# A change to a kernel

A Trainium2 kernel in Tile. Each change is traced through the code before it is run; then its result is given, and at the end why.

## The inputs

From the reference program:

~~~python
D_MODEL = 1024
BATCH = 1
SEQ = 512
DEPTH = 2
CTX_LEN = 256
GRID_W = 64
D_FF = 2816
N_MOD = 9
EPS = 1e-6
ROPE_BASE = 10000.0
Q_BLOCK = 128
MLA_HEADS = 8
MLA_NOPE = 64
MLA_ROPE = 32
MLA_V = 64
MLA_Q_LORA = 384
MLA_KV_LORA = 256
CONV_CH = 512
CONV_WIDTH = 31
HEAD_DIM = 64
GQA_HEADS = 8
GQA_KV_HEADS = 2
NA_HEADS = 8
WIN_H = 8
WIN_W = 16
EVEN_KV_COLS = MLA_KV_LORA + MLA_ROPE
EVEN_CONV_OFF = EVEN_KV_COLS + MLA_Q_LORA
EVEN_COLS = EVEN_CONV_OFF + 2 * CONV_CH
GQA_KV_W = GQA_KV_HEADS * HEAD_DIM
GQA_Q_W = GQA_HEADS * HEAD_DIM
NA_W = NA_HEADS * HEAD_DIM
ODD_KV_COLS = 2 * GQA_KV_W + 2 * NA_W
ODD_COLS = ODD_KV_COLS + GQA_Q_W + NA_W
MIX_OUT = MLA_HEADS * MLA_V + CONV_CH
kernel_name = "hybrid_conv_mla_gqa_natten_dit_block"
_drawn_inputs = setup_inputs
def setup_inputs(seed: int = 0) -> dict:
    key = jax.random.key(seed)
    k_x, k_c, k_ctx, k_cc, k_layers = jax.random.split(key, 5)
    inputs = {
        "x": jax.random.normal(k_x, (BATCH, SEQ, D_MODEL), jnp.float32),
        "c": jax.random.normal(k_c, (BATCH, D_MODEL), jnp.float32),
        "ctx": jax.random.normal(k_ctx, (BATCH, CTX_LEN, D_MODEL), jnp.float32),
        "c_ctx": jax.random.normal(k_cc, (D_MODEL,), jnp.float32),
    }
    layer_keys = jax.random.split(k_layers, DEPTH)
    for i in range(DEPTH):
        inputs.update(_layer_params(layer_keys[i], i))
    return inputs
def setup_inputs(seed=0):
    import zlib
    import numpy as np
    out = dict(_drawn_inputs(seed))
    spreads = {}
    factors = {'ctx': 3.265,
     'l0_mod_b': 3.49,
     'l0_ffn1_norm': 8.0,
     'l0_mix_norm': 8.0,
     'l0_mla_q_norm': 8.0,
     'l0_mla_w_uq': 3.418,
     'l0_mla_kv_norm': 8.0,
     'l0_mla_q_gain': 8.0,
     'l0_mla_k_gain': 8.0,
     'l0_conv_glu_b': 29.136,
     'l0_conv_dw_b': 30.141,
     'l0_conv_ln_g': 41.557,
     'l0_conv_ln_b': 38.529,
     'l0_ffn2_norm': 8.0,
     'l1_mod_b': 4.047,
     'l1_ffn1_norm': 8.0,
     'l1_mix_norm': 8.0,
     'l1_gqa_q_gain': 26.163,
     'l1_gqa_k_gain': 8.0,
     'l1_na_q_gain': 8.0,
     'l1_na_k_gain': 8.0,
     'l1_na_rpb': 57.869,
     'l1_ffn2_norm': 31.92}
    for name, (base, spread) in spreads.items():
        noise = np.random.default_rng([zlib.crc32(name.encode()), seed]).standard_normal(out[name].shape)
        drawn = base * np.exp(spread * noise) if base else spread * noise
        out[name] = __import__('jax').numpy.asarray(drawn.astype(out[name].dtype))
    for name, factor in factors.items():
        out[name] = (out[name] * factor).astype(out[name].dtype)
    return out
~~~

## The kernel

This version passes the check below. Parts that the changes do not touch are left out, as marked.

~~~python
from contextlib import ExitStack
import numpy as np
import concourse.bass as bass
import concourse.tile as tile
from concourse import mybir
F32 = mybir.dt.float32
F32R = mybir.dt.float32r
I32 = mybir.dt.int32
AF = mybir.ActivationFunctionType
ALU = mybir.AluOpType
AX = mybir.AxisListType
D = 1024
DFF = 2816
NF = DFF // 128
NL = 512
NC = 256
NT = NL + NC
EPS = 1e-6
CHUNKS = (8, 7, 7)
AREA = 1544
AREA_A = 1536
AREA_D = 1626
AREA_E = 1566
YW = NL + NC + 45
CW = NL + NC + 15
C1 = NL + 15
MLA_SCALE = 96.0 ** -0.5
HD_SCALE = 64.0 ** -0.5
NEG = -1.0e30
LNREG = ((0, 512, 0), (512, 768, C1))
PEC = (1, 3)
LN0 = 4
HI_ACT = True
LO_LATER = True
CONVHI = "pool"
KORD = (0, 1, 2, 5, 3, 4, 7, 6)
OSP = (38, 41, 44)
QNP = (0, 0, 0)
Q3 = 0
QN_E = lambda nc: nc.vector
PRE = ()
PRE1 = ()
NKE = lambda nc: nc.vector
OORD = (0, 1, 4, 2, 5, 3, 6, 7)
OSP1 = ((6, 4), (6, 7), (7, 2))
GS = 0
GT = 5
QTV = True
ROPE_E = lambda nc, i: nc.vector
LR, LT, LV = 2, 4, 7
ORD = "SLTXRHMUVB"
HD = 0
NLATE = 3
D0 = 4
RBD = 5
RBW = 1
EVQ = ((1, 3), (1, 2, 3, 4, 5), (1, 3))
NS0 = (0, 0, 1, 1)
EVB = (1, 1)
NQA = ()
RAWD = (0, 5)
BA = 1
SPLIT = (1, 1, 2, 4)
QUART = (3, 4, 6, 7)
QUART6 = (2, 4, 5, 6)
_COLS = {}
def _cols():
    if _COLS:
        return _COLS
    off = 0
    for name, n in (
        ("modb0", 72), ("modb1", 72), ("nrm0", 24), ("nrm1", 24), ("sel", 8),
        ("kvg", 2), ("qg", 3), ("gq96", 1), ("gk96", 1), ("glub", 8), ("dw", 124), ("dwb", 4),
        ("lng", 4), ("lnb", 4), ("gkr", 32), ("gqr", 32),
        ("gqq", 64), ("gqk", 64),
        ("ident", 128),
    ):
        _COLS[name] = (off, n)
        off += n
    _COLS["_n"] = (off, 0)
    return _COLS
class Kern:
    def __init__(self, tc, es, ins, out, dbg=None):
        self.tc = tc
        self.PTs, self.po = [], None
        self.pre = []
        self.cb = None
        self.HA = "D"
        self.nc = tc.nc
        self.I = ins
        self.out = out
        self.dbg = dbg or {}
        self.uid = 0
        self.pdn = 0
        pool = lambda n, b, **k: es.enter_context(tc.tile_pool(name=n, bufs=b, **k))
        const = pool("const", 1)
        self.wr = pool("wr", 2)
        self.mr = pool("mr", 2)
        self.ws = pool("ws", 3)
        self.tmp = pool("tmp", 8)
        self.cbp = pool("cbp", 1)
        self.st = pool("st", 8)
        self.sts = pool("sts", 24)
        self.psa = pool("psa", 2, space=bass.MemoryType.PSUM)
        self.psb = pool("psb", 1, space=bass.MemoryType.PSUM)
        self.pss = pool("pss", 2, space=bass.MemoryType.PSUM)
        nc = self.nc
        cols = _cols()
        self.sT = self.cbt()[:, 0:256].rearrange("p (k n) -> p k n", n=32)
        nc.sync.dma_start(self.sT, ins["cT"])
        nc.scalar.activation(self.sT, self.sT, AF.Silu)
        self.small = const.tile([128, cols["_n"][0]], F32, name="small")
        nc.scalar.dma_start(self.small, ins["small"])
        self.sl = pool("sl", 1)
        self.rb = const.tile([128, NT], F32, name="rb")
        self.acc = const.tile([128, NT], F32, name="acc")
        self.mod = [const.tile([128, 72, 2], F32, name=f"mod{i}") for i in range(2)]
        self.xs4 = const.tile([128, 32], F32, name="xs4")
        self.am = const.tile([128, 8, 2], F32, name="am")
        self.hg = const.tile([128, 8, 2], F32, name="hg")
        self.ones = const.tile([128, 128], F32, name="ones")
        nc.vector.memset(self.ones, 1.0)
        self.epst = const.tile([128, 1], F32, name="epst")
        nc.vector.memset(self.epst, EPS)
        self.identr = const.tile([128, 128], F32R, name="identr")
        nc.vector.tensor_copy(self.identr, self.col("ident"))
        self.gcomb = const.tile([128, 1], F32, name="gcomb")
        self.nagq = const.tile([128, 64], F32, name="nagq")
        self.evflip = 0
    def col(self, name):
        o, n = _cols()[name]
        return self.small[:, o:o + n]
    def nm(self, p):
        self.uid += 1
        return f"{p}{self.uid}"
    def area(self, tag):
        w = AREA_D if tag in ("D0", "D1") else AREA_E if tag[0] == "D" else AREA_A if tag[0] in "AE" else AREA
        return self.sl.tile([128, w], F32, name=self.nm(tag + "_"), tag=tag)
    def rows(self, tags, w, n=8, per=2):
        if isinstance(tags, str):
            tags = [tags + str(i) for i in range(4)]
        ts = [self.area(t) for t in tags[:(n + per - 1) // per]]
        return [ts[i // per][:, (i % per) * w:(i % per + 1) * w] for i in range(n)]
    def t768(self):
        return self.tmp.tile([128, CW + 1], F32, name=self.nm("t"), tag="t")[:, :NT]
    def cbt(self):
        return self.cbp.tile([128, 2048], F32, name=self.nm("cb"), tag="cb")
    def mt(self):
        return self.mr.tile([128, 1024], F32, name=self.nm("m"), tag="m")
    def stat(self, n):
        if n <= 8:
            return self.sts.tile([128, 8], F32, name=self.nm("sm"), tag="sm")[:, :n]
        return self.st.tile([128, 48], F32, name=self.nm("st"), tag="st")[:, :n]
    def pda(self):
        return self.psa.tile([128, 1024], F32, name=self.nm("pa"), tag="pa")
    def pdb(self):
        return self.psb.tile([128, 1024], F32, name=self.nm("pb"), tag="pb")
    def pd(self):
        self.pdn += 1
        return self.pdb() if self.pdn % 3 == 0 else self.pda()
    def p1(self):
        return self.pss.tile([128, 512], F32, name=self.nm("p1"), tag="p1")
    def mm(self, out, l, r, st, sp):
        self.nc.tensor.matmul(out, l.bitcast(F32R), r.bitcast(F32R), start=st, stop=sp)
    def mmf(self, out, l, r, st, sp):
        self.nc.tensor.matmul(out, l, r, start=st, stop=sp)
    def tt(self, o, a, b, op, e=None):
        (e or self.nc.vector).tensor_tensor(o, a, b, op=op)
    def stt(self, o, a, s, b, op0, op1):
        self.nc.vector.scalar_tensor_tensor(o, a, s, b, op0=op0, op1=op1)
    def raw(self, src, n):
        r = self.wr.tile([128, 1024], F32, name=self.nm("r"), tag="r")[:, :n]
        self.nc.sync.dma_start(r, src)
        return r
    def unit(self, src, n, pin=lambda i: i, r=None):
        r = self.raw(src, n) if r is None else r
        hi = self.ws.tile([128, 1024], F32R, name=self.nm("wh"), tag="wh")[:, :n]
        lo = self.ws.tile([128, 1024], F32R, name=self.nm("wl"), tag="wl")[:, :n]
        pin(self.nc.scalar.copy(hi, r))
        pin(self.nc.vector.tensor_tensor(lo, r, hi.bitcast(F32), op=ALU.subtract))
        return hi, lo
    def pcopy(self, o, a, s=1.0):
        self.nc.gpsimd.tensor_scalar(o, a, s, 1.0, op0=ALU.mult, op1=ALU.mult)
    def evac(self, o, a):
        self.evflip ^= 1
        if self.evflip:
            self.nc.scalar.copy(o, a)
        else:
            self.nc.vector.tensor_copy(o, a)
    def split(self, hi, lo, src, he="act"):
        hr = hi.bitcast(F32R)
        if he == "act":
            self.nc.scalar.copy(hr, src)
        elif he == "pool":
            self.pcopy(hr, src)
        else:
            self.nc.vector.tensor_copy(hr, src)
        self.tt(lo.bitcast(F32R), src, hi, ALU.subtract)
    def rstd(self, ss, n, inv_n, mul=None, pin=lambda i: i, bits=False):
        nc = self.nc
        v = self.stat(n)
        s = self.stat(n)
        r = self.stat(n)
        t = self.stat(n)
        if isinstance(inv_n, float):
            inv_n = [(lambda a: a, inv_n)]
        for sl, iv in inv_n:
            pin(nc.vector.tensor_scalar(sl(v), sl(ss), iv, EPS, op0=ALU.mult, op1=ALU.add))
        if bits:
            pin(nc.vector.tensor_scalar(s.bitcast(I32), v.bitcast(I32), 1, None, op0=ALU.logical_shift_right))
            pin(nc.vector.tensor_scalar(r.bitcast(I32), s.bitcast(I32), -1.0, float(0x5f3759df), op0=ALU.mult, op1=ALU.add))
        else:
            pin(nc.scalar.activation(s, v, AF.Sqrt))
            pin(nc.vector.reciprocal(r, s))
        for _ in range(3 if bits else 1):
            pin(nc.vector.scalar_tensor_tensor(t, r, -0.5, v, op0=ALU.mult, op1=ALU.mult))
            pin(nc.vector.tensor_tensor(t, t, r, op=ALU.mult))
            pin(nc.vector.scalar_tensor_tensor(r, t, 1.5, r, op0=ALU.add, op1=ALU.mult))
        if mul is not None:
            pin(nc.vector.tensor_scalar(r, r, mul, None, op0=ALU.mult))
        return r
    def rb_from_acc(self, inv_n, nt, t0=0):
        for f in self.rb_steps(inv_n, nt, lambda i: i, self.t768, t0):
            f()
# ... lines 225 to 229 left out
        def f0():
            c["ps"] = self.p1()
            for t in range(k):
                ts = slice(t0 + t * 128, t0 + (t + 1) * 128)
                pin(nc.tensor.matmul(c["ps"][:, t:t + 1], self.acc[:, ts], self.ones[:, 0:1], start=True, stop=True))
        def f1():
            r = self.rstd(c["ps"][:, :k], k, inv_n, None, pin, True)
            c["dg"] = buf()[:, :nt]
            pin(nc.vector.tensor_tensor(c["dg"].rearrange("p (t n) -> p t n", n=128), self.col("ident").unsqueeze(1).broadcast_to((128, k, 128)),
                                        r.unsqueeze(2).broadcast_to((128, k, 128)), op=ALU.mult))
        def f2(a, b):
            c[a] = self.p1()[:, 0:b - a]
            pin(nc.tensor.matmul(c[a], self.ones, c["dg"][:, a:b], start=True, stop=True))
        def f3(a, b):
            pin(nc.scalar.copy(self.rb[:, t0 + a:t0 + b], c[a]))
# ... lines 245 to 249 left out
    def mod_unit(self, both=False):
# ... lines 251 to 255 left out
        if both and k % 2:
            u = self.wr.tile([128, 1024], F32, name=self.nm("r"), tag="r")
        else:
            u = self.mr.tile([128, 1024], F32, name=self.nm("m"), tag="m")
        nc.sync.dma_start(u, self.I[f"modw{L}"][k * 128:(k + 1) * 128, m * 1024:(m + 1) * 1024])
        for c in range(4):
            nc.tensor.matmul(self.mps[32 * c:32 * c + 32, 0:256], self.sT[:, k, :], u[:, c * 256:(c + 1) * 256],
                             start=(k == 0), stop=(k == 7), tile_position=(0, 32 * c))
        self.mk += 1
        if self.mk < 8:
# ... lines 266 to 277 left out
    def mod_dve(self):
# ... lines 279 to 288 left out
        for v in range(nv):
            o = u
            if v < nv - 1:
                o = self.tmp.tile([128, CW + 1], F32, name=self.nm("t"), tag="t")[:, :512].bitcast(mybir.dt.bfloat16)
# ... lines 293 to 300 left out
    def mv(self, L, m):
        return 1 if L == 1 and m > 4 else 2
    def bg(self):
        if self.mq:
            self.mod_dve()
    def need(self, L, m):
        while (L, m) in self.mq:
            self.mod_dve()
    def set_am(self, L, j, m):
        g = self.col(f"nrm{L}")[:, j * 8:(j + 1) * 8].unsqueeze(2).broadcast_to((128, 8, 2))
        nv = self.mv(L, m)
        self.stt(self.am[:, :, :nv], self.mod[L][:, m * 8:(m + 1) * 8, :nv], 1.0, g[:, :, :nv], ALU.add, ALU.mult)
    def segs(self, lat_only):
        return ((0, NL, 0),) if lat_only else ((0, NL, 0), (NL, NT, 1))
    def sq_acc(self, d, b, a=0, pin=lambda i: i):
        x = self.xv[d][:, a:b]
        acc = self.acc[:, a:b]
        if d == 0:
            pin(self.nc.scalar.activation(acc, x, AF.Square))
        else:
            t = self.t768()[:, :b - a]
            pin(self.nc.scalar.activation(t, x, AF.Square))
            self.tt(acc, acc, t, ALU.add, self.nc.gpsimd)
# ... lines 324 to 333 left out
    def prep_rows(self, lat_only):
        W = 514 if lat_only else 770
        self.xh = self.rows("B", W)
        self.xl = self.rows("C", W)
    def prep_shift(self, L, m, lat_only):
        W = 514 if lat_only else 770
        sh = self.mod[L][:, m * 8:(m + 1) * 8, :]
        for d in range(8):
            sd = sh[:, d, 0:1].broadcast_to((128, 2)) if lat_only else sh[:, d, :]
            self.split(self.xh[d][:, W - 2:W], self.xl[d][:, W - 2:W], sd, "dve")
    def shift_cols(self, L, m):
        xs = self.xs4.rearrange("p (k s v) -> p k s v", k=8, s=2)
        self.split(xs[:, :, 0, :], xs[:, :, 1, :], self.mod[L][:, m * 8:(m + 1) * 8, :], "dve")
    def ffn(self, win, wout, lat_only, after, mid=None, late=None, fill=(), raws=(), split=None):
        nc = self.nc
        nt = NL if lat_only else NT
        W = nt + 2
# ... lines 351 to 360 left out
        off = 0
        d0 = 8 if split is None else D0
        if lat_only:
            v2 = lambda p: p.rearrange("p (b n) -> p b n", b=2)[:, :, :256]
# ... lines 365 to 395 left out
        def shifts():
            late[2]()
            for u, (wh, wl) in kept:
                for k in range(8):
                    ks = slice(k * 128, (k + 1) * 128)
                    self.mm(pt[u][:, 768:772], wh[:, ks], xs[:, k], k == 0, False)
                    self.mm(pt[u][:, 768:770], wl[:, ks], xs[:, k, 0:2], False, k == 7)
# ... lines 403 to 462 left out
    def set_hg(self, L, m, f):
        nv = self.mv(L, m)
        self.nc.vector.tensor_scalar(self.hg[:, :, :nv], self.mod[L][:, m * 8:(m + 1) * 8, :nv], f, None, op0=ALU.mult)
    def mix_rows(self):
        self.hh = self.rows("B", NT)
        self.hl = self.rows("C", NT)
# ... lines 469 to 478 left out
    def sweep(self, src, off, N, kper, tiles, first=None, mid=None):
        nd = (len(tiles) + 1) // 2
        pds = [self.pd() for _ in range(nd)]
        pt = [pds[i // 2][:, (i % 2) * 512:(i % 2) * 512 + N] for i in range(len(tiles))]
        kept = []
        def part(k, kn, w, ts_):
            wh, wl = w
            for kk in range(kn):
                ws = slice(kk * N, (kk + 1) * N)
                for t in ts_:
                    ts = slice(t * 128, (t + 1) * 128)
                    for j, (h, w) in enumerate(((self.hh, wh), (self.hl, wh), (self.hh, wl))):
                        self.mm(pt[t], h[k + kk][:, ts], w[:, ws], k + kk == 0 and j == 0, k + kk == 7 and j == 2)
        for k in range(0, 8, kper):
            kn = min(kper, 8 - k)
            kept.append((k, kn, self.unit(src[:, off + k * N:off + (k + kn) * N], kn * N)))
            part(*kept[-1], tiles[:first])
            if mid and k + kn == 4:
                mid()
        if first is not None:
            for a in kept:
                part(*a, tiles[first:])
        return pt
    def up_tile(self, ps, hi, lo, t, ws, c0, N):
        n = len(ws)
        ts = slice(t * 128, (t + 1) * 128)
        for k in range(n):
            wh, wl = ws[k]
            for j, (h, w) in enumerate(((hi, wh), (lo, wh), (hi, wl))):
                self.mm(ps[:, :N], h[k][:, ts], w[:, c0:c0 + N], k == 0 and j == 0, k == n - 1 and j == 2)
    def pin(self, ins):
        self.tc.keep_in_program_order(ins)
    def flow(self, items, wo, pre):
        nc = self.nc
        pin = self.pin
        st = {}
        later = []
        bias = {}
        put = []
        N = len(items)
        for i in range(N + LV):
            for o in ORD:
                if o == "B" and i + BA < N or o == "S" and i == 0:
                    for b in range(0 if o == "S" else i + BA, i + BA + (o == "B")):
                        if b not in bias:
                            bias[b] = items[b][4]() if len(items[b]) > 4 else None
                if o == "S" and i < N:
                    S, n = items[i][:2]
                    ps = S()
                elif o == "T" and LT <= i < N + LT:
                    P, _, m = st[i - LT]
                    pt = self.pdb()
                    for k in range(m // 128):
                        ks = slice(k * 128, (k + 1) * 128)
                        pin(nc.tensor.transpose(pt[:, ks], P[:, ks], self.col("ident")))
                    PT = self.t768()
                    pin(nc.scalar.copy(PT[:, :m], pt[:, :m]))
                    st[i - LT] = PT
                elif o == "R" and LR <= i < N + LR:
                    P, sm, m = st[i - LR]
                    ri = self.stat(1)
                    pin(nc.vector.reciprocal(ri, sm))
                    pin(nc.gpsimd.tensor_scalar(P[:, :m], P[:, :m], ri, 1.0, op0=ALU.mult, op1=ALU.mult))
                elif o == "M" and i < N:
                    if bias[i] is not None:
                        pin(nc.vector.tensor_tensor(ps[:, 0:256], ps[:, 0:256], bias.pop(i), op=ALU.add))
                    nm = self.stat(1)
                    pin(nc.vector.tensor_reduce(nm, ps[:, :n], axis=AX.X, op=ALU.max, negate=True))
                    P = self.t768()
                    sm = self.stat(1)
                    pin(nc.scalar.activation(P[:, :n], ps[:, :n], AF.Exp, bias=nm, accum_out=sm))
                    st[i] = (P, sm, n)
                elif o == "V" and i >= LV:
                    put.append(items[i - LV][2](st.pop(i - LV)))
                elif o == "H":
                    while len(put) > HD:
                        f = put.pop(0)
                        if f:
                            f()
                elif o == "L":
                    for f in later:
                        f()
                    later = []
                elif o == "U" and i in pre:
                    self.pre.append(self.unit(wo[len(self.pre)], 1024, pin))
                elif o == "X" and i < N:
                    later += [r for r in [f() for f in items[i][3]] if r]
        for f in later + put:
            if f:
                f()
    def pair_values(self, PT, second, col, v0, v1):
        self.PTs.append(PT)
        if not second:
            return
        if self.po is None:
            self.po = self.p1()
        n = len(v0)
        for kt in range(n):
            for i, v in enumerate((v0[kt], v1[kt])):
                self.pin(self.nc.tensor.matmul(self.po[i * 64:(i + 1) * 64, col:col + 128], v,
                                               self.PTs[i][:, kt * 128:(kt + 1) * 128], start=(kt == 0),
                                               stop=(kt == n - 1), tile_position=(0, i * 64)))
        self.PTs = []
    def put_heads(self, o, h, a, b, last):
        po = self.po[:, a:b]
        if last:
            self.po = None
        return lambda: self.put(o, h, po)
    def put(self, o, h, po):
        r = slice((h % 2) * 64, (h % 2) * 64 + 64)
        n = o.shape[-1] // 256
        ov = o.rearrange("p (a b n) -> p a b n", b=2, n=128)
        pv = po.rearrange("p (a n) -> p a n", a=n)
        self.pin(self.nc.vector.tensor_copy(ov[r, :, 0, :], pv[0:64]))
        self.pin(self.nc.vector.tensor_copy(ov[r, :, 1, :], pv[64:128]))
    def rope_tables(self, gname, cname, n, h):
        T = self.t768()[:, :4 * n * h].rearrange("p (i t j) -> p i t j", i=4, t=n)
        g = self.col(gname)
        tb = self.t768()[:, :2 * n * h]
        self.nc.sync.dma_start(tb, self.I[cname])
        cs, sn = (tb[:, i * n * h:(i + 1) * n * h].rearrange("p (t j) -> p t j", t=n) for i in range(2))
        g1 = g[:, :h].unsqueeze(1).broadcast_to((128, n, h))
        g2 = g[:, h:2 * h].unsqueeze(1).broadcast_to((128, n, h))
        for i, (a, b) in enumerate(((g1, cs), (g2, sn), (g1, sn), (g2, cs))):
            self.tt(T[:, i, :, :], b, a, ALU.mult)
        return T
    def conv_unit(self, c):
        nc = self.nc
        pp = []
        for gu in range(2):
            wh, wl = self.unit(self.I["wconv"][c * 2 + gu], 1024)
            p = self.pd()
            pp.append(p)
            for k in range(8):
                ks = slice(k * 128, (k + 1) * 128)
                for i, (w, x) in enumerate(((wh, self.hh), (wh, self.hl), (wl, self.hh))):
                    for a, b in ((0, 512), (512, 768)):
                        self.mm(p[:, a:b], w[:, ks], x[k][:, a:b], k == 0 and i == 0, k == 7 and i == 2)
        sg = self.t768()
        gb = self.col("glub")
        nc.scalar.activation(sg, pp[1][:, :768], AF.Sigmoid, bias=gb[:, 4 + c:5 + c])
        yl = self.yb[c][:, 15:527].rearrange("p (r w) -> p w r", r=8)
        self.stt(yl, pp[0][:, 0:512].rearrange("p (w r) -> p w r", r=8), gb[:, c:c + 1],
                 sg[:, 0:512].rearrange("p (w r) -> p w r", r=8), ALU.add, ALU.mult)
        self.stt(self.yb[c][:, 15 + C1:15 + C1 + NC], pp[0][:, 512:768], gb[:, c:c + 1], sg[:, 512:768], ALU.add, ALU.mult)
    def conv_fan(self, c, Y):
        nc = self.nc
        y = self.yb[c]
        n = CW + 28
        for s in range(4):
            for g in range(4):
                m = min(n, YW - s)
                e = (nc.sync, nc.scalar)[(s + g) % 2]
                e.dma_start(Y[g][32 * s:32 * s + 32, 0:m], y[32 * g:32 * g + 32, s:s + m])
    def conv_mm(self, c, Y):
        nc = self.nc
        wd = self.mt()
        nc.sync.dma_start(wd, self.I["wdw"][PEC.index(c)])
        p = self.pd()
        for j in range(8):
            for a, b, o in LNREG:
                for g in range(4):
                    nc.tensor.matmul(p[32 * g:32 * g + 32, a:b], wd[:, j * 128 + 32 * g:j * 128 + 32 * g + 32],
                                     Y[g][:, o + 4 * j:o + 4 * j + b - a], start=j == 0, stop=j == 7, tile_position=(0, 32 * g))
        for a, b, o in LNREG:
            nc.scalar.activation(self.cv[c][:, o:o + b - a], p[:, a:b], AF.Identity, bias=self.col("dwb")[:, c:c + 1])
    def conv_taps(self, c, lo, hi, pin=lambda i: i):
        nc = self.nc
        y = self.yb[c]
        cv = self.cv[c]
        dw = self.col("dw")[:, c * 31:(c + 1) * 31]
        for w in range(lo, hi):
            yw = y[:, w:w + CW]
            if w == 0:
                pin(nc.scalar.activation(cv, yw, AF.Identity, bias=self.col("dwb")[:, c:c + 1], scale=dw[:, 0:1]))
            else:
                pin(nc.vector.scalar_tensor_tensor(cv, yw, dw[:, w:w + 1], cv, op0=ALU.mult, op1=ALU.add))
    def conv_ln(self):
        nc = self.nc
        pin = self.pin
        cv = self.cv
        def centre(c):
            for a, b, o in LNREG:
                y = cv[c][:, o:o + b - a]
                pin(nc.vector.tensor_tensor(y, y, self.rb[:, a:b], op=ALU.add))
        def sq(c):
            t = self.acc if c == 0 else self.mt()
            for a, b, o in LNREG:
                pin(nc.scalar.activation(t[:, a:b], cv[c][:, o:o + b - a], AF.Square))
            if c:
                pin(nc.gpsimd.tensor_tensor(self.acc, self.acc, t[:, :NT], op=ALU.add))
        def scale(c):
            for a, b, o in LNREG:
                y = cv[c][:, o:o + b - a]
                pin(nc.vector.tensor_tensor(y, y, self.rb[:, a:b], op=ALU.mult))
        rb = self.rb_steps(1.0 / 512, NT, pin, self.mt)
        mm = lambda i: (rb[i](), rb[i + 1])[1]
        no = lambda: None
        st = [lambda c=c: (lambda: centre(c)) for c in range(4)]
        st += [f for c in range(4) for f in (lambda c=c: sq(c), no)]
        st += [no, lambda: mm(0), no, no, lambda: mm(2), no, lambda: mm(4), no]
        st += [lambda c=c: scale(c) for c in range(4)]
        return st
    def conv_act(self):
        nc = self.nc
        ops = []
        for c0, th, tl in ((0, "E0", "E1"), (2, "D2", "D3")):
            ss = []
            for c in (c0, c0 + 1):
                z = self.cv[c]
                s = self.t768()
                g = self.col("lng")[:, c:c + 1]
                bb = self.col("lnb")[:, c:c + 1]
                nc.scalar.activation(s[:, 0:512].rearrange("p (w r) -> p r w", r=8),
                                     z[:, 0:512].rearrange("p (r w) -> p r w", r=8), AF.Silu, bias=bb, scale=g)
                nc.scalar.activation(s[:, 512:768], z[:, C1:C1 + 256], AF.Silu, bias=bb, scale=g)
                ss.append(s)
            hi = self.rows([th], NT, 2)
            lo = self.rows([tl], NT, 2)
            for i in range(2):
                self.split(hi[i], lo[i], ss[i], CONVHI)
                ops.append((hi[i], lo[i]))
        return ops
    def even_mixer(self):
        nc = self.nc
        self.yb = self.rows(["D0", "D1"], YW, 4)
        self.cv = self.rows(["D2", "D3"], CW, 4)
        E0, E1, E2 = (self.area(n) for n in ("E0", "E1", "E2"))
        natB = [E0[:, 384 * t:384 * (t + 1)] for t in range(4)] + [E1[:, 384 * t:384 * (t + 1)] for t in range(2)]
        natA = [E1[:, 768 + 256 * t:1024 + 256 * t] for t in range(3)] + [E2[:, 256 * t:256 * (t + 1)] for t in range(3)]
        kr = E2[:, 768:960].rearrange("p (t n) -> p t n", t=6)
        Y = [self.area(n)[:, :CW + 28] for n in ("A0", "A1", "A2", "A3")]
        for a in Y:
            nc.gpsimd.memset(a[96:128, CW + 27:CW + 28], 0.0)
        for c in range(4):
            for a, b in ((0, 15), (527, 542), (YW - 15, YW)):
                nc.vector.memset(self.yb[c][:, a:b], 0.0)
        self.tt(self.gcomb[:, :], self.col("gq96"), self.col("gk96"), ALU.mult)
        pt = self.sweep(self.I["wA"], 0, 288, 3, range(6), 4)
        sA = self.stat(12)
        for t in range(6):
            nc.vector.tensor_copy(natA[t], pt[t][:, 0:256])
            nc.vector.tensor_copy(kr[:, t, :], pt[t][:, 256:288])
            junk = self.t768()
            nc.scalar.activation(junk[:, :256], pt[t][:, 0:256], AF.Square, accum_out=sA[:, 2 * t:2 * t + 1])
            nc.scalar.activation(junk[:, 256:288], pt[t][:, 256:288], AF.Square, accum_out=sA[:, 2 * t + 1:2 * t + 2])
        v2 = lambda a, i: a.rearrange("p (t i) -> p t i", i=2)[:, :, i]
        rA = self.rstd(sA, 12, [(lambda a: v2(a, 0), 1.0 / 256), (lambda a: v2(a, 1), 1.0 / 32)])
        for t in range(6):
            self.pcopy(natA[t], natA[t], rA[:, 2 * t:2 * t + 1])
        self.conv_unit(0)
        self.conv_unit(1)
        self.conv_fan(1, Y)
        self.conv_unit(2)
        self.conv_mm(1, Y)
        self.conv_unit(3)
        self.conv_fan(3, Y)
        pt = self.sweep(self.I["wB"], 0, 384, 2, range(6))
        sB = self.stat(6)
        for t in range(6):
            (nc.scalar.copy if EVB[0] else nc.vector.tensor_copy)(natB[t], pt[t])
            junk = self.t768()
            nc.scalar.activation(junk[:, :384], pt[t], AF.Square, accum_out=sB[:, t:t + 1])
        rB = self.rstd(sB, 6, 1.0 / 384)
        for t in range(6):
            nc.scalar.activation(natB[t], natB[t], AF.Copy, scale=rB[:, t:t + 1])
        self.conv_mm(3, Y)
        X = self.cbt()
        self.cb = None
        E3 = self.area("E3")
        wk = []
        for k, (hi, lo) in enumerate(((X[:, 0:1024], X[:, 1024:2048]), (E3[:, 0:1024], self.mt()))):
            r = self.raw(self.I["wukv"][k], 1024)
            self.split(hi, lo, r)
            wk.append((hi, lo))
        cq6 = self.rows("B", NT, 6)
        ck4 = self.rows(["B3", "C3"], NT, 4)
        ckh, ckl = ck4[:2], ck4[2:]
        cqh, cql = cq6[:3], cq6[3:]
        def lora_t(nat, hi, lo, n, gn):
            for k in range(n):
                p = self.pd()
                for t in range(6):
                    nc.tensor.transpose(p[:, t * 128:(t + 1) * 128], nat[t][:, k * 128:(k + 1) * 128], self.col("ident"))
                g = self.col(gn)[:, k:k + 1]
                nc.scalar.activation(hi[k].bitcast(F32R), p[:, :768], AF.Copy, scale=g)
                self.stt(lo[k].bitcast(F32R), p[:, :768], g, hi[k], ALU.mult, ALU.subtract)
        lora_t(natA, ckh, ckl, 2, "kvg")
        lora_t(natB, cqh, cql, 3, "qg")
        hv = lambda a: a.rearrange("p (h e) -> p h e", e=96)
        Ka = [self.area(n)[:, 0:1536] for n in ("A0", "A1", "A2")]
        K = [hv(a[:, i * 768:(i + 1) * 768]) for a in Ka for i in range(2)]
        h8 = lambda a: a.rearrange("p (h e) -> p h e", h=8)
        self.tt(kr, kr, v2(rA, 1).unsqueeze(2).broadcast_to((128, 6, 32)), ALU.mult)
        gk = self.col("gkr")
        self.tt(kr[:, 4:6, :], kr[:, 4:6, :], gk.unsqueeze(1).broadcast_to((128, 2, 32)), ALU.mult)
        T = self.rope_tables("gkr", "ropem", 4, 16)
        tm = [self.t768()[:, 0:64].rearrange("p (t j) -> p t j", t=4) for _ in range(4)]
        x1, x2 = kr[:, 0:4, 0:16], kr[:, 0:4, 16:32]
        for i, x in enumerate((x1, x2, x1, x2)):
            self.tt(tm[i], x, T[:, i, :, :], ALU.mult)
        self.tt(x1, tm[0], tm[1], ALU.subtract)
        self.tt(x2, tm[2], tm[3], ALU.add)
        for t in range(6):
            self.evac(K[t][:, :, 64:96], kr[:, t, :].unsqueeze(1).broadcast_to((128, 8, 32)))
        Qa = [self.area(n)[:, 0:1536] for n in ("E0", "E1", "C2")]
        Q = [hv(a[:, i * 768:(i + 1) * 768]) for a in Qa for i in range(2)]
        ws = [self.unit(self.I["wuq"][k], 768) for k in range(3)]
        T = self.rope_tables("gqr", "ropem", 4, 16)
        gq = self.col("gqr")
        for u in range(3):
            qp = Qa[u].rearrange("p (t h e) -> p t h e", t=2, e=96)
            qn, qr = qp[:, :, :, 0:64], qp[:, :, :, 64:96]
            sQ = self.stat(32)
            for i in range(2):
                t = u * 2 + i
                p = self.pda()
                self.up_tile(p, cqh, cql, t, ws, 0, 512)
                self.up_tile(p[:, 512:768], cqh, cql, t, ws, 512, 256)
                nc.scalar.copy(Q[t][:, :, 0:64], h8(p[:, 0:512]))
                nc.scalar.copy(Q[t][:, :, 64:96], h8(p[:, 512:768]))
                sq = self.t768()
                nc.scalar.activation(sq, p[:, 0:768], AF.Square)
                nc.vector.tensor_reduce(sQ[:, i * 8:i * 8 + 8], h8(sq[:, 0:512]), axis=AX.X, op=ALU.add)
                nc.vector.tensor_reduce(sQ[:, 16 + i * 8:24 + i * 8], h8(sq[:, 512:768]), axis=AX.X, op=ALU.add)
            rQ = self.rstd(sQ, 32, [(lambda a: a[:, 0:16], 1.0 / 64), (lambda a: a[:, 16:32], 1.0 / 32)], MLA_SCALE)
            rv = lambda a, n: a.rearrange("p (t h) -> p t h", t=2).unsqueeze(3).broadcast_to((128, 2, 8, n))
            self.tt(qr, qr, rv(rQ[:, 16:32], 32), ALU.mult)
            if u == 2:
                self.tt(qr, qr, gq.unsqueeze(1).unsqueeze(1).broadcast_to((128, 2, 8, 32)), ALU.mult)
                self.tt(qn, qn, rv(rQ[:, 0:16], 64), ALU.mult, nc.gpsimd if QNP[u] else None)
                continue
            tm = [self.t768()[:, 0:512].rearrange("p (t h s j) -> p t h s j", t=2, h=8, s=2) for _ in range(2)]
            for i in range(2):
                for s_ in range(2):
                    self.tt(tm[i][:, :, :, s_, :], qr[:, :, :, s_ * 16:s_ * 16 + 16],
                            T[:, 2 * i + s_, 2 * u:2 * u + 2, :].unsqueeze(2).broadcast_to((128, 2, 8, 16)), ALU.mult, ROPE_E(nc, i))
            self.tt(qr[:, :, :, 0:16], tm[0][:, :, :, 0, :], tm[0][:, :, :, 1, :], ALU.subtract)
            self.tt(qr[:, :, :, 16:32], tm[1][:, :, :, 0, :], tm[1][:, :, :, 1, :], ALU.add)
            self.tt(qn, qn, rv(rQ[:, 0:16], 64), ALU.mult, nc.gpsimd if QNP[u] else None)
        V = self.rows("C", 512, 6, 3)
        Kp = [a.rearrange("p (t h e) -> p t h e", t=2, e=96) for a in Ka]
        for t in range(6):
            i = t % 2
            p = self.pd()
            self.up_tile(p, ckh, ckl, t, wk, 0, 512)
            self.up_tile(p[:, 512:1024], ckh, ckl, t, wk, 512, 512)
            (nc.scalar.copy if EVB[1] else nc.vector.tensor_copy)(K[t][:, :, 0:64], h8(p[:, 0:512]))
            nc.scalar.copy(V[t], p[:, 512:1024])
            sq = self.t768()
            nc.scalar.activation(sq[:, 0:512], p[:, 0:512], AF.Square)
            if i == 0:
                sK = self.stat(16)
            nc.vector.tensor_reduce(sK[:, i * 8:i * 8 + 8], h8(sq[:, 0:512]), axis=AX.X, op=ALU.add)
            if i:
                rK = self.rstd(sK, 16, 1.0 / 64)
                kn = Kp[t // 2][:, :, :, 0:64]
                self.tt(kn, kn, rK.rearrange("p (t h) -> p t h", t=2).unsqueeze(3).broadcast_to((128, 2, 8, 64)), ALU.mult, QN_E(nc))
        for c in (0, 2):
            self.conv_taps(c, 0, 31)
        bufs = [self.rows(t, NT, 4) for t in (["B0", "B1"], ["B3", "C3"], ["E2", "E3"])]
        def quarter(h, j, pin=self.pin):
            kth, ktl, qth, qtl = (b[0:96, :] for b in bufs[h % 3])
            p = (self.p1() if pin == self.pin else self.pd())[0:96, 0:384]
            nat, hi, lo = (K, kth, ktl) if j < 2 else (Q, qth, qtl)
            t0 = (j % 2) * 3
            cs = slice(t0 * 128, t0 * 128 + 384)
            hi, lo = hi[:, cs], lo[:, cs]
            for t in range(3):
                pin(nc.tensor.transpose(p[:, t * 128:(t + 1) * 128], nat[t0 + t][:, h, :], self.col("ident")))
            g = self.gcomb[0:96, :] if j < 2 else self.ones[0:96, 0:1]
            if HI_ACT:
                pin(nc.scalar.activation(hi.bitcast(F32R), p, AF.Copy, scale=g))
            else:
                pin(nc.vector.tensor_scalar(hi.bitcast(F32R), p, g, None, op0=ALU.mult))
            f = lambda: pin(nc.vector.scalar_tensor_tensor(lo.bitcast(F32R), p, g, hi, op0=ALU.mult, op1=ALU.subtract))
            if pin == self.pin and LO_LATER:
                return f
            f()
        mu = self.pd()
        for a, b, o in LNREG:
            for c in range(4):
                nc.tensor.matmul(mu[:, a:b], self.ones, self.cv[c][:, o:o + b - a], start=c == 0, stop=c == 3)
        nc.scalar.activation(self.rb, mu[:, 0:NT], AF.Copy, scale=-1.0 / 512)
        for j in (2, 3, 0, 1):
            quarter(0, j, lambda i: i)
        ln = self.conv_ln()
        O = self.rows(["B2", "A3"], NT, 4)
        done = {}
        def osplit(j, pin=lambda i: i):
            if j < 2:
                if 0 not in orow:
                    orow[0] = self.rows(["E2", "E3"], NT, 4)
                hi, lo = orow[0][j], orow[0][2 + j]
            else:
                hi, lo = self.rows([("D0", "D1")[j - 2]], NT, 2)
            pin(nc.scalar.copy(hi.bitcast(F32R), O[j]))
            pin(nc.vector.tensor_tensor(lo.bitcast(F32R), O[j], hi, op=ALU.subtract))
            return hi, lo
        orow = {}
        def mk(h, t):
            gs, n = (((0, 512, 0), (512, 768, 512)), 768) if t < 4 else (((512, 768, 0),), 256)
            kt0, nk = (0, 6) if t < 4 else (4, 2)
            def S():
                kth, ktl, qth, qtl = (b[0:96, :] for b in bufs[h % 3])
                ts = slice(t * 128, (t + 1) * 128)
                s = self.pda()
                for j, (q, k) in enumerate(((qth, kth), (qtl, kth), (qth, ktl))):
                    for a, b, o in gs:
                        self.pin(nc.tensor.matmul(s[:, o:o + b - a], q[:, ts].bitcast(F32R), k[:, a:b].bitcast(F32R),
                                                  start=j == 0, stop=j == 2))
                return s
            def V_(PT):
                vs = [V[kt0 + kt][:, h * 64:(h + 1) * 64] for kt in range(nk)]
                self.pair_values(PT, t % 2, (t // 2) * 128, vs, vs)
                if t == 5:
                    return self.put_heads(O[h // 2], h, 0, 384, True)
            ex = []
            if Q3 and h == 0 and t == 0:
                ex.append(lambda: quarter(0, 3))
            if 1 <= t <= 4 and h < 7:
                ex.append(lambda: quarter(h + 1, t - 1))
            if h * 6 + t in OSP:
                ex.append(lambda: done.update({OSP.index(h * 6 + t): osplit(OSP.index(h * 6 + t), self.pin)}))
            if h * 6 + t >= LN0 and ln:
                ex.append(ln.pop(0))
            return S, n, V_, ex
        self.flow([mk(h, t) for h in range(8) for t in range(6)], self.I["wo0"], PRE)
        for f in ln:
            f = f()
            if f:
                f()
        ops = [osplit(j) if j not in done else done[j] for j in range(4)]
        return ops + self.conv_act()
    def rope_q(self, x, T, nh):
        tm = [self.t768()[:, 0:nh * 32].rearrange("p (h j) -> p h j", h=nh) for _ in range(4)]
        x1, x2 = x[:, :, 0:32], x[:, :, 32:64]
        e = (self.nc.vector, self.nc.gpsimd, self.nc.vector, self.nc.gpsimd)
        for i, y in enumerate((x1, x2, x1, x2)):
            self.tt(tm[i], y, T[i].unsqueeze(1).broadcast_to((128, nh, 32)), ALU.mult, e[i])
        self.tt(x1, tm[0], tm[1], ALU.subtract)
        self.tt(x2, tm[2], tm[3], ALU.add, self.nc.gpsimd)
    def head_stats(self, src, dst, sq, nh):
        self.nc.scalar.activation(sq[:, :nh * 64], src, AF.Square)
        self.nc.vector.tensor_reduce(dst, sq[:, :nh * 64].rearrange("p (h e) -> p h e", h=nh), axis=AX.X, op=ALU.add)
    def odd_mixer(self):
        nc = self.nc
        A0, A1, D2, D3, E2, E3 = (self.area(n) for n in ("A0", "A1", "D2", "D3", "E2", "E3"))
        h8 = lambda a: a.rearrange("p (h e) -> p h e", h=8)
        cq = [h8(A0[:, 512 * t:512 * (t + 1)]) for t in range(3)] + [h8(A1[:, 0:512])]
        ck = A1[:, 512:1280].rearrange("p (t h e) -> p t h e", t=6, h=2)
        nkr = [self.area(n)[:, 0:1536] for n in ("A2", "A3")]
        nk = [h8(a[:, 512 * t:512 * (t + 1)]) for a in nkr for t in range(3)]
        nqr = [D2[:, 0:1536], D3[:, 0:512]]
        nv = self.rows(["D0", "D1"], 512, 6, 3)
        nq = [h8(D2[:, 512 * t:512 * (t + 1)]) for t in range(3)] + [h8(D3[:, 0:512])]
        cv = D3[:, 512:1280].rearrange("p (t n) -> p t n", t=6)
        bias = self.rows(["E0", "E1"], 384, 8, 4)
        v64 = E2[:, 0:1536].rearrange("p (t n) -> p t n", t=3)
        X = self.cbt()
        self.cb = None
        tms = [X[:, i * 256:(i + 1) * 256] for i in range(3)]
        cnt = []
        mask = E3[:, 0:1024].rearrange("p (b y) -> p b y", b=4)
        nc.scalar.dma_start(mask, self.I["mask"].rearrange("p (b y) -> p b y", b=4))
        for h in range(8):
            nc.scalar.dma_start(bias[h], self.I["rpbT"][:, h * 384:(h + 1) * 384])
        W = self.I["wodd"]
        hv = lambda a, n: a.rearrange("p (h e) -> p h e", h=n)
        pt = self.sweep(W, 0, 512, 2, range(4))
        sq_ = self.stat(32)
        for t in range(4):
            (nc.scalar.copy if t in EVQ[0] else nc.vector.tensor_copy)(cq[t], hv(pt[t], 8))
            self.head_stats(pt[t], sq_[:, t * 8:(t + 1) * 8], self.t768(), 8)
        pt = self.sweep(W, 4096, 256, 4, range(6))
        sk_ = self.stat(12)
        for t in range(6):
            nc.vector.tensor_copy(ck[:, t], hv(pt[t][:, 0:128], 2))
            nc.scalar.copy(cv[:, t], pt[t][:, 128:256])
            self.head_stats(pt[t][:, 0:128], sk_[:, t * 2:(t + 1) * 2], self.t768(), 2)
        rq = self.rstd(sq_, 32, 1.0 / 64, HD_SCALE)
        rk = self.rstd(sk_, 12, 1.0 / 64)
        T = self.rope_tables("gqk", "ropeh", 4, 32)
        self.tt(ck, ck, rk.rearrange("p (t h) -> p t h", t=6).unsqueeze(3).broadcast_to((128, 6, 2, 64)), ALU.mult)
        for t in range(4):
            self.rope_q(ck[:, t], [T[:, i, t, :] for i in range(4)], 2)
        self.tt(ck[:, 4:6], ck[:, 4:6], self.col("gqk").unsqueeze(1).unsqueeze(1).broadcast_to((128, 2, 2, 64)), ALU.mult)
        T = self.rope_tables("gqq", "ropeh", 4, 32)
        for t in range(4):
            self.tt(cq[t], cq[t], rq[:, t * 8:(t + 1) * 8].unsqueeze(2).broadcast_to((128, 8, 64)), ALU.mult)
            self.rope_q(cq[t], [T[:, i, t, :] for i in range(4)], 8)
        tb = self.t768()[:, :128]
        nc.sync.dma_start(tb, self.I["nag"])
# ... lines 972 to 998 left out
        def gq_split(h, pin):
            if h == 0:
                gk[0] = self.mr.tile([128, 1024], F32R, name=self.nm("m"), tag="m")
                gk[0], gk[1] = gk[0][:, 0:512], gk[0][:, 512:1024]
            elif h > 1:
                gk[h] = self.ws.tile([128, 1024], F32R, name=self.nm("wh"), tag="wh")[:, 0:512]
# ... lines 1005 to 1009 left out
            def f():
                for ts, x in xs:
                    pin(nc.vector.tensor_tensor(pv[:, ts, 1, :], x, pv[:, ts, 0, :].bitcast(F32), op=ALU.subtract))
            return f
        def gq_T(h, pin):
            p = self.p1()
            for t in range(4):
                pin(nc.tensor.transpose(p[:, t * 128:(t + 1) * 128].bitcast(F32R), gk[h][:, t * 128:(t + 1) * 128], self.identr))
            return lambda: pin((nc.vector.tensor_copy if QTV else nc.scalar.copy)(QT[h % 2].bitcast(F32R), p))
        for h in range(2):
            gq_split(h, plain)()
        KH, KL, QT = [], [], []
# ... lines 1022 to 1041 left out
        P_ = self.pin
# ... lines 1043 to 1051 left out
        def na_split(h, j):
            if j == 0:
                pk[h] = [self.mr.tile([128, 1024], F32, name=self.nm("m"), tag="m") for _ in range(2)]
# ... lines 1055 to 1078 left out
        def mkg(h, t):
            g = h // 4
            def S():
                s = self.pda()
                q = QT[h % 2][:, t * 128:(t + 1) * 128]
                for j, k in enumerate((KH[g], KL[g])):
                    for a, b in ((0, 512), (512, 768)):
                        self.pin(nc.tensor.matmul(s[:, a:b], q.bitcast(F32R), k[:, a:b].bitcast(F32R), start=j == 0, stop=j == 1))
                return s
            def V_(PT):
                vs = [cv[:, kt, g * 64:(g + 1) * 64] for kt in range(6)]
                self.pair_values(PT, t % 2, (t // 2) * 128, vs, vs)
                if t == 3:
                    return self.put_heads(Og[h // 2], h, 0, 256, False)
            return S, 768, V_
        WS = (0, 64, 192, 256)
# ... lines 1095 to 1097 left out
            def values(ws):
                lat = [nv[ws // 128 + j] if ws % 128 == 0 else v64[:, ws // 128 + j, :] for j in range(2)]
                return [v[:, c] for v in lat + [nv[4], nv[5]]]
            def S():
                kb, q0, q1 = kqs[h % 2]
                s = self.pda()
                for a, o in ((WS[b], 0), (512, 256)):
                    for j in range(2):
                        self.pin(nc.tensor.matmul(s[:, o:o + 256], (q0, q1)[j][:, b * 128:(b + 1) * 128].bitcast(F32R),
                                                  kb[:, a:a + 256].bitcast(F32R), start=j == 0, stop=j == 1))
                return s
            def B():
                tm = tms[len(cnt) % 3]
                cnt.append(0)
                self.pin(nc.gpsimd.tensor_tensor(tm, bias[h][:, y0:y0 + 256], mask[:, b, :], op=ALU.add))
                return tm
            def V_(PT):
                self.pair_values(PT, b % 2, 256 + (b // 2) * 128, values(WS[b - b % 2]), values(WS[b - b % 2 + 1]))
                if b == 3:
                    return self.put_heads(On[h // 2], h, 256, 512, True)
# ... lines 1118 to 1135 left out
        def add(it, ex):
            items.append((it[0], it[1], it[2], ex) + tuple(it[3:]))
        L = lambda f, *a: (lambda: f(*a))
# ... lines 1139 to 1185 left out
    def dump(self, name):
        if name in self.dbg:
            for d in range(8):
                self.nc.gpsimd.dma_start(self.dbg[name][:, d, :self.xv[d].shape[-1]], self.xv[d])
    def build(self):
        nc = self.nc
        I = self.I
# ... lines 1193 to 1205 left out
        def shift0():
            self.shift_cols(0, 0)
            self.prep_shift(0, 0, False)
        for L in range(2):
            last = L == 1
            nt = NL if last else NT
            def gate(m):
                self.need(L, m)
                self.set_hg(L, m, 0.5)
            def spill(d, segs=self.segs(False)):
                for a, b, v in segs:
                    self.sq_acc(d, b, a)
                    if not (last and v):
                        nc.gpsimd.dma_start(I["xs"][:, d, a:b], self.xv[d][:, a:b])
            segs = self.segs(False)
            def halves(d, v):
                spill(d, segs[v:v + 1])
                if v and d == RBD:
                    self.rb_from_acc(1.0 / D, NL)
                    self.mix_rows()
# ... lines 1226 to 1229 left out
            def ready():
                self.need(L, 4)
                self.need(L, 3)
                self.set_am(L, 1, 4)
# ... lines 1234 to 1243 left out
            def after_mix(d):
                self.prep(d, last)
                self.sq_acc(d, nt)
            self.mix_out(I[f"wo{L}"], ops, L, last, after_mix)
            self.dump(f"mx_{L}")
            def mid2():
                if not last:
                    self.need(1, 1)
                    self.set_am(1, 0, 1)
                    self.need(1, 0)
                    self.prep_rows(False)
                    self.prep_shift(1, 0, False)
            def after2(d):
                if last:
                    nc.scalar.dma_start(self.out[:, d, :], self.xv[d])
                else:
                    self.prep(d, False)
                    self.sq_acc(d, NT)
# ... lines 1262 to 1264 left out
def _units(w):
    n = w.shape[1] // 128
    return np.ascontiguousarray(w.reshape(-1, 128, n, 128).transpose(2, 1, 0, 3).reshape(n, 128, -1))
def _win(w):
    w = w.reshape(8, 128, 2, NF, 128)
    return np.ascontiguousarray(w.transpose(3, 2, 1, 0, 4).reshape(NF * 2, 128, 1024))
def _wout(w):
    w = w.reshape(NF, 128, 8, 128)
    o, f0 = [], 0
    for n in CHUNKS:
        for d in range(8):
            o.append(w[f0:f0 + n, :, d].transpose(1, 0, 2).reshape(-1))
        f0 += n
    return np.concatenate(o)
def _rows(w):
    return np.ascontiguousarray(w.reshape(8, 128, -1).transpose(1, 0, 2).reshape(128, -1))
def _pp(v):
    return np.ascontiguousarray(v.reshape(-1, 128).T)
def _rope_perm(n):
    return np.concatenate([np.arange(0, n, 2), np.arange(1, n, 2)])
def _rope(dim):
    t = np.arange(NL)
    n = dim // 4
    inv = (np.float32(10000.0) ** (-np.arange(n, dtype=np.float32) / np.float32(n))).astype(np.float32)
    row = (t // 64).astype(np.float32)
    col = (t % 64).astype(np.float32)
    ang = np.concatenate([row[:, None] * inv, col[:, None] * inv], axis=-1).astype(np.float32)
    lay = lambda a: np.ascontiguousarray(_perm(a).reshape(4, 128, -1).transpose(1, 0, 2).reshape(128, -1).astype(np.float32))
    return lay(np.cos(ang)), lay(np.sin(ang))
def _perm(a):
    return a.reshape(8, 64, -1).transpose(1, 0, 2).reshape(NL, -1)
def _rpb_table(rpb):
    H = rpb.shape[0]
    T = np.zeros((128, H, 48, 8), rpb.dtype)
    pad = np.zeros((H, 15, 63), rpb.dtype)
    pad[:, :, 16:47] = rpb
    for c in range(16):
        for r in range(8):
            T[c * 8 + r] = pad[:, 7 - r:15 - r, 15 - c:63 - c].transpose(0, 2, 1)
    return T.reshape(128, -1)
def _mask():
    m = np.full((128, 4, 32, 8), NEG, np.float32)
    st = (0, 8, 24, 32)
    for b in range(4):
        for c in range(16):
            col = 16 * b + c
            s = min(max(col - 8, 0), 48) - st[b]
            m[c * 8:(c + 1) * 8, b, s:s + 16, :] = 0.0
    return m.reshape(128, -1)
# ... lines 1314 to 1327 left out
    def put(name, v):
        o, n = cols[name]
        small[:v.shape[0] if v.ndim == 2 else 128, o:o + n] = v
# ... lines 1331 to 1390 left out
def build(nc, arrays, dbg=()):
    ins = {}
    for n, v in arrays.items():
        ins[n] = nc.dram_tensor("in_" + n, v.shape, mybir.dt.from_np(v.dtype), kind="ExternalInput").ap()
    out = nc.dram_tensor("out_0", (128, 8, NL), F32, kind="ExternalOutput").ap()
    ins["xs"] = nc.dram_tensor("xs", (128, 8, NT), F32).ap()
    dg = {n: nc.dram_tensor("dbg_" + n, (128, 8, NT), F32, kind="ExternalOutput").ap() for n in dbg}
# ... lines 1398 to 1411 left out
~~~

## The check

Each version is built for the chip and then run in the instruction-level simulator with its race detector on. The run must end, and the outputs must be finite and agree with the reference within bounds. A version can fail by a data race, a semaphore race, a deadlock, NaN or inf, wrong values, a read of memory that it has not written, or a refusal by the build. The simulator fills memory that was never written with NaN and refuses most reads of bytes that still belong to an earlier tile. Tile gives a tile its slot at its first write; tiles of one tag take their slots in the order in which the code first writes them, while other ready work may be reordered; a deadlock over slots is found when the kernel is built. The race detector takes semaphore waits and drains, with what follows from them, as order. Queue order serves between TensorE's matmuls and transposes, except in the row-tile case below; on another engine it does not order a compute instruction's write after an earlier compute instruction's read, whatever the distance. It also counts as data races, when nothing orders them, two engines on one PSUM bank and 32-partition quadrant, reads included; two matmuls from different row tiles of one tiling mode into one bank and quadrant; and two Pool instructions in which different Q7 cores both read or both write the same 16 partitions, the cores being counted from each operand's start partition. A wait on an engine's compute instruction covers its earlier compute instructions. Most reads of SBUF or PSUM bytes last written under another tensor's name are refused, padding included.

## Change 1, to the kernel above

~~~diff
--- before.py
+++ after.py
@@ -51,8 +51,8 @@
 ORD = "SLTXRHMUVB"
 HD = 0
 NLATE = 3
-D0 = 4
-RBD = 5
+D0 = 3
+RBD = 3
 RBW = 1
 EVQ = ((1, 3), (1, 2, 3, 4, 5), (1, 3))
 NS0 = (0, 0, 1, 1)
@@ -630,16 +630,16 @@
                 m = min(n, YW - s)
                 e = (nc.sync, nc.scalar)[(s + g) % 2]
                 e.dma_start(Y[g][32 * s:32 * s + 32, 0:m], y[32 * g:32 * g + 32, s:s + m])
-    def conv_mm(self, c, Y):
+    def conv_mm(self, c, Y, n=8):
         nc = self.nc
         wd = self.mt()
         nc.sync.dma_start(wd, self.I["wdw"][PEC.index(c)])
         p = self.pd()
-        for j in range(8):
+        for j in range(n):
             for a, b, o in LNREG:
                 for g in range(4):
                     nc.tensor.matmul(p[32 * g:32 * g + 32, a:b], wd[:, j * 128 + 32 * g:j * 128 + 32 * g + 32],
-                                     Y[g][:, o + 4 * j:o + 4 * j + b - a], start=j == 0, stop=j == 7, tile_position=(0, 32 * g))
+                                     Y[g][:, o + 4 * j:o + 4 * j + b - a], start=j == 0, stop=j == n - 1, tile_position=(0, 32 * g))
         for a, b, o in LNREG:
             nc.scalar.activation(self.cv[c][:, o:o + b - a], p[:, a:b], AF.Identity, bias=self.col("dwb")[:, c:c + 1])
     def conv_taps(self, c, lo, hi, pin=lambda i: i):
@@ -711,6 +711,8 @@
         for a in Y:
             nc.gpsimd.memset(a[96:128, CW + 27:CW + 28], 0.0)
         for c in range(4):
+            if c == 3:
+                nc.vector.memset(self.cv[c][:, 512:527], 0.0)
             for a, b in ((0, 15), (527, 542), (YW - 15, YW)):
                 nc.vector.memset(self.yb[c][:, a:b], 0.0)
         self.tt(self.gcomb[:, :], self.col("gq96"), self.col("gk96"), ALU.mult)
@@ -730,8 +732,8 @@
         self.conv_unit(1)
         self.conv_fan(1, Y)
         self.conv_unit(2)
+        self.conv_unit(3)
         self.conv_mm(1, Y)
-        self.conv_unit(3)
         self.conv_fan(3, Y)
         pt = self.sweep(self.I["wB"], 0, 384, 2, range(6))
         sB = self.stat(6)
@@ -742,7 +744,7 @@
         rB = self.rstd(sB, 6, 1.0 / 384)
         for t in range(6):
             nc.scalar.activation(natB[t], natB[t], AF.Copy, scale=rB[:, t:t + 1])
-        self.conv_mm(3, Y)
+        self.conv_mm(3, Y, 4)
         X = self.cbt()
         self.cb = None
         E3 = self.area("E3")
@@ -834,8 +836,8 @@
                 rK = self.rstd(sK, 16, 1.0 / 64)
                 kn = Kp[t // 2][:, :, :, 0:64]
                 self.tt(kn, kn, rK.rearrange("p (t h) -> p t h", t=2).unsqueeze(3).broadcast_to((128, 2, 8, 64)), ALU.mult, QN_E(nc))
-        for c in (0, 2):
-            self.conv_taps(c, 0, 31)
+        for c, w in ((0, 0), (2, 0), (3, 16)):
+            self.conv_taps(c, w, 31)
         bufs = [self.rows(t, NT, 4) for t in (["B0", "B1"], ["B3", "C3"], ["E2", "E3"])]
         def quarter(h, j, pin=self.pin):
             kth, ktl, qth, qtl = (b[0:96, :] for b in bufs[h % 3])
~~~

### Trace

1. The hunks, in diff order.
 - Constants: `D0` 4→3 and `RBD` 5→3. They steer the split part of `ffn` and the trigger in `halves` (tags B and C, `rb`, `acc`).
 - `conv_mm` gains `n=8`, which bounds `j` and places `stop`. It touches one `pd` tile, one `mt` tile and the four `Y` tiles.
 - A Vector memset of `self.cv[3][:, 512:527]`, in the second half of the D3 tile.
 - `conv_unit(3)` moves ahead of `conv_mm(1, Y)`. This touches tags pa, pb, wh, wl, r and t.
 - `conv_mm(3, Y, 4)`: `j` runs 0..3 for channel block 3.
 - `conv_taps` gains `(3, 16)`: fifteen Vector operations in place on `cv[3]`, reading `yb[3]`.

2. `D0`. The printed line is `d0 = 8 if split is None else D0`. Without a split all eight d are treated alike, so d below `d0` reads as the whole part and d from `d0` to 7 as the split part. With 3, five d are split instead of four. The loop that consumes `d0`, and any weights or PSUM it holds across the two passes, are in the omitted lines of `ffn`, so their capacity cannot be formed here.

3. `RBD`. The trigger is `if v and d == RBD:` followed by `self.rb_from_acc(1.0 / D, NL)` and `self.mix_rows()`. Could the row statistic be taken before all eight d have been added to `acc[:, 0:512]`?
 - `spill(d, segs[v:v+1])` adds one segment of one d.
 - If segment 0 of every split d precedes segment 1, the old firing at (d=5, v=1) was the second of 4, 5, 6, 7, and the new firing at (d=3, v=1) is the first of 3, 4, 5, 6, 7.
 - d=3 is not below the new `D0` of 3, so it falls in the split part. With the old `D0` of 4 it would not have. The new `RBD` needs the lower `D0`, and both move.
 - Columns 0:512 are then complete, and `rb_from_acc` reads only those with `t0=0`. The order of the two passes is itself omitted, so this rests on the reading in step 2.

4. Does `mix_rows` at an earlier d take B and C from a live reader? It only calls `tile()`, and a slot is taken at the first write. Any earlier writes into `hh` and `hl` would come from `mix_h` in the omitted lines after the trigger, as would the place where `ready` sets `am` relative to them. Nothing printed contradicts the earlier trigger.

5. `conv_mm` with `n=4`. `conv_fan` puts `y[32g+ch, x+s]` on partition `32*s+ch` of `Y[g]`, so block `j` at offset `o+4*j` covers taps 4j..4j+3.
 - j=0 gives taps 0..3, j=1 gives 4..7, and j=3 gives 12..15. The sum is therefore taps 0..15.
 - `conv_taps(3, 16, 31)` adds taps 16..30. That makes 31 taps, each once.
 - The bias enters once, through `bias=self.col("dwb")`. The `w == 0` branch, which would overwrite `cv` and add it again, is not taken, because `w` starts at 16.
 - `dw[:, w:w+1]` for c=3 is columns 93+16..93+30 of 124, within `("dw", 124)`. The host fill of that field is partly omitted; its width has room for four blocks of 31.

6. PSUM flags. Each (region, g) pair has `start` at j=0 and `stop` at j=3. Region 0:512 is one bank and 512:768 lies in the next. The g groups occupy different 32-partition quadrants. The Trainium skill's PSUM page says a first matmul clears the bits of its bank on the quadrants it writes, so no group disturbs another. All have row position 0, so no two row tiles meet. `n=8` for c=1 leaves `j == n - 1` at 7, as before.

7. `Y` reads. The largest column for n=4 is 527+12+256 = 795, and for n=8 it is 811. The fan writes min(811, 813-s) columns, which is 810 for s=3. The Pool memset of column 810 on partitions 96:128 supplies the last one. All bytes are written.

8. The gap. `conv_mm` writes `cv[3]` at 0:512 and 527:783, while each tap reads `cv` over 0:783. Would columns 512:527 be NaN? `cv[3]` is `D3[:, 783:1566]`, and the new memset writes its columns 512:527 under the same tile name. With the two activation ranges this covers 0:783 exactly. `cv[1]` takes no taps, so its gap stays unread. LNREG later skips the gap in any case.

9. The memset makes D3's first write earlier. Could it wait on something later in code order, and so deadlock with one buffer? D3 is named in the mixer only by `self.rows(["D2", "D3"], CW, 4)`, then by the new tiles in `conv_act` after the flow. Earlier D3 users belong to the finished feed-forward section. `yb` on D1 is already first written at the same place. No later instruction is needed to free the slot.

10. Tap inputs. `y[:, w:w+CW]` at w=16 is 16:799 and at w=30 is 30:813. `yb` has 0:15, 527:542 and 798:813 from memsets, and 15:527 and 542:798 from `conv_unit`. All 813 columns exist and are finite.

11. Ordering of the taps. The first one reads what the scalar engine wrote in `conv_mm(3)` and what the memset wrote, and each next tap reads its predecessor in place. The Trainium skill's vector page warns that a same-engine read after write needs a wait; these are ordinary tracked accesses to one tile with no critical section, so Tile places the waits. Operands are fp32 SBUF with partition start 0, the same form as for c=0 and 2. The reader `mu` and `conv_ln` come later in code.

12. Moving `conv_unit(3)`. Does the PSUM rotation break? Takes after the first sweep were 2,2,2,1,2,3,1 and are now 2,2,2,2,1,3,1, a sum of 13 either way, so this move by itself changes no later phase. Any three consecutive `pd` calls give two pa and one pb, enough for a sweep; a unit takes two. Each tile is drained before its successor is needed, with no instruction pinned here.

13. `Y` reuse. Code order is fan(1), mm(1), fan(3), mm(3), and `conv_unit(3)` writes `yb[3]` before fan(3). The overwrite of `Y` after mm(1) is a tracked write after read. `yb[3]` is still held during the taps: the next D1 tile comes from `osplit(3)`, called in or after the flow.

14. Weighing. The convolution changes close on arithmetic: 16 + 15 taps, one bias, a filled gap, legal slots. The riskiest new access is the tap read of `cv[3][:, 512:527]`, closed by `nc.vector.memset(self.cv[c][:, 512:527], 0.0)`. What remains is the unseen use of `D0` and `RBD`: too early a statistic would give wrong values, too many held tiles a build deadlock. Neither shows in printed lines, and the pair moved consistently. The forecast is a pass.

Verdict before the run: it passes the check (chance of passing: 82 in 100).

### Result

The version passed the check.

## Why change 1 passed

A near version read memory that it had not written, or went out of bounds:

~~~text
RuntimeError: Attempt to read data for sbuf tensor D3_615_4942 (id: 549) accessed memory that's potentially conflicting with
  - D3_30_194 (line 138, 
~~~

From that version to this one:

~~~diff
--- before.py
+++ after.py
@@ -712,4 +712,6 @@
             nc.gpsimd.memset(a[96:128, CW + 27:CW + 28], 0.0)
         for c in range(4):
+            if c == 3:
+                nc.vector.memset(self.cv[c][:, 512:527], 0.0)
             for a, b in ((0, 15), (527, 542), (YW - 15, YW)):
                 nc.vector.memset(self.yb[c][:, a:b], 0.0)
~~~

The place most easily broken is the gap in `cv[3]`. `conv_mm` writes it only through `LNREG`, at 0:512 and 527:783, so columns 512:527 get nothing. For c=3 the change adds `self.conv_taps(c, w, 31)` with w=16, whose in-place operation reads all 783 columns of `cv`; `cv[1]` takes no taps, so its gap is never read. The line that keeps this right is `nc.vector.memset(self.cv[c][:, 512:527], 0.0)` under `if c == 3:`. It writes the 15 missing columns under the mixer's own D3 tile.

The near version differs only by that memset. Its run was refused reading `D3_615_4942`, whose bytes were potentially conflicting with `D3_30_194`, an earlier tile of tag D3. The reader is likely the first tap of c=3; the message as printed does not name the instruction. The rule comes from the check and the message: most reads of bytes last written under another tile's name are refused, even where, as here, the results in the gap are later skipped by `LNREG`.

The arithmetic holds too: blocks j=0..3 give taps 0..15, the vector loop gives 16..30, and the bias enters once. The simulator pass settles nothing about the chip.

The trace in hindsight. The forecast was right. Step 8 decided it, asking who writes columns 512:527 and finding the added memset; the near version's message confirms that this was the real risk, showing up as a refused read of an earlier tile's bytes. Recounted: 0:512, 512:527 and 527:783 make up 783 columns; 16 + 15 is 31 taps; the `pd` takes sum to 13 in both orders; the largest `Y` end is 795 for n=4 and 811 for n=8. Steps 2, 3 and 4 rested on left-out lines of `ffn`, `halves` and `mix_h`, and step 9 took the earlier D3 users as finished. The pass settles those doubts for this version: neither the `D0` and `RBD` pair nor the earlier first write of D3 broke the check.

To carry over. When a full-width in-place operation is added to a buffer that was filled only by regions, check that every column between the regions is written under the same tile before the first read, even if the results there are never used.
